# A change to a kernel

A Trainium2 kernel in raw Bass. Each change is traced through the code before it is run; then its result is given, and at the end why.

## The inputs

From the reference program:

~~~python
D_MODEL = 1024
BATCH = 1
SEQ = 512
DEPTH = 2
N_MIXERS = 2
S5_GROUP = 16
S5_GROUPS = D_MODEL // S5_GROUP
S5_STATE = 64
N_HEADS = 16
HEAD_DIM = D_MODEL // N_HEADS
IDX_HEADS = 8
IDX_DIM = 64
TOPK_MAX = 256
Q_BLOCK = 128
ROPE_THETA = 10000.0
D_FF = ((8 * D_MODEL // 3 + 255) // 256) * 256
N_S5 = (DEPTH + 1) // 2
N_DSA = DEPTH // 2
DSA_PROJ = 3 * D_MODEL + IDX_HEADS * IDX_DIM + IDX_DIM + IDX_HEADS
EPS = 1e-6
DEPTH_2 = 1
HEAD_DIM_2 = 64
MEM_LEN = 256
NORM_EPS = 1e-6
NEG = -1e30
SCALE = HEAD_DIM_2 ** -0.5
A_HEADS = 4
A_CONFIGS = ((128, 1), (512, 4), (2048, 16))
B_HEADS = 4
SB_BLOCK = 128
C_HEADS = 4
C_KV_HEADS = 2
C_WINDOW = 128
D_HEADS = 4
MOBA_BLOCK = 256
MOBA_TOPK = 3
MOBA_QCHUNK = 16
BAND_BLOCK = 128
REL_BUCKETS = 32
REL_MAX_DIST = 2048
A_BIAS_LO = 0
C_BIAS_LO = A_HEADS
D_BIAS_LO = A_HEADS + C_HEADS
REL_HEADS = A_HEADS + C_HEADS + D_HEADS
X_HEADS = 4
X_HEAD_DIM = 64
X_W = X_HEADS * X_HEAD_DIM
X_SCALE = X_HEAD_DIM ** -0.5
def setup_inputs(seed=0):
    out = dict(first_inputs(seed))
    for name, value in second_inputs(seed + 1).items():
        if name != "x":
            out[name + "_2"] = value
    return out
def setup_inputs(seed=0):
    import zlib
    import numpy as np
    out = dict(_drawn_inputs(seed))
    spreads = {}
    factors = {'s5_lambda_re': 8.0,
     'dsa_q_norm': 8.0,
     'dsa_k_norm': 8.0,
     'g_mix_2': 3.471,
     'g_group_2': 4.552,
     'sinks_2': 8.0,
     'g_cross_2': 8.0,
     'g_mem_2': 8.0,
     'g_mlp_2': 4.118,
     'g_final_2': 2.745}
    for name, (base, spread) in spreads.items():
        noise = np.random.default_rng([zlib.crc32(name.encode()), seed]).standard_normal(out[name].shape)
        drawn = base * np.exp(spread * noise) if base else spread * noise
        out[name] = jnp.asarray(drawn.astype(out[name].dtype))
    for name, factor in factors.items():
        out[name] = (out[name] * factor).astype(out[name].dtype)
    return out
~~~

## The kernel

This version passes the check below. Parts that the changes do not touch are left out, as marked.

~~~python
from contextlib import ExitStack
import numpy as np
import concourse.bass as bass
from concourse import mybir
F32 = mybir.dt.float32
F32R = mybir.dt.float32r
I32 = mybir.dt.int32
ALU = mybir.AluOpType
ACT = mybir.ActivationFunctionType
AX = mybir.AxisListType
P = 128
S = 512
D = 1024
TB = S // P
KT = D // P
EPS = 1e-6
NEG = -1e30
BIG = 2.0 ** 100
G, GH, GP = 64, 16, 64
CH = P // GH
NC = S // CH
GB = P // GH
NB = G // GB
# ... lines 24 to 30 stand in the diff
TOPK = min(256, S // 4)
ROUNDS = TOPK // 8
DSA_W = 3 * D + NI * HD + HD + NI
FF = 2816
FT = FF // P
FF2 = 4096
MLP_PARTS = 2
MT = FF2 // P // MLP_PARTS
MEM = 256
NREL = 12
BUCKETS = 32
BIAS_W = S + P - 1
SLOT = 2048
GAINS = ["norm_mix0", "norm_mix1", "norm_ffn0", "norm_ffn1", "g_mix", "g_cross", "g_mem", "g_mlp", "g_group", "s5_d"]
def shape_constants():
    f = np.float32
    row, col = np.arange(P)[:, None], np.arange(P)[None, :]
    masks = np.stack([np.where(col <= row, 0, -NEG), col >= row, col < row], 1).astype(f)
    inv = f(10000.0) ** (-np.arange(0, HD, 2, dtype=f) / f(HD))
    ang = np.arange(S, dtype=f)[:, None] * inv[None, :]
    cos, sin = np.cos(ang).astype(f), np.sin(ang).astype(f)
    rope = np.stack([np.concatenate([cos, cos], 1), np.concatenate([-sin, sin], 1)])
    rope = np.ascontiguousarray(rope.reshape(2, TB, P, HD).transpose(2, 0, 1, 3))
    dist = np.arange(BIAS_W) - (P - 1)
    n = np.maximum(dist, 0)
    big = 16 + (np.log(np.maximum(n, 1).astype(f) / f(16)) / f(np.log(128.0)) * f(16)).astype(np.int32)
    bucket = np.where(n < 16, n, np.minimum(big, BUCKETS - 1))
    times = np.where(dist >= 0, (n <= 128).astype(int) + (n % 4 == 0) + (n % 16 == 0), 0)
    basis = np.zeros((BUCKETS + 3, BIAS_W), f)
    basis[bucket, np.arange(BIAS_W)] = 1
    basis[BUCKETS] = np.where(times > 0, np.log(np.maximum(times, 1)), NEG)
    basis[BUCKETS + 1] = np.where((dist >= 0) & (dist < 128), 0, NEG)
    basis[BUCKETS + 2] = np.where(dist >= 0, 0, NEG)
    pick = np.zeros((3, NREL), f)
    pick[np.arange(NREL) // 4, np.arange(NREL)] = 1
    sign = np.where(np.arange(P) < GP, 1, -1).astype(f)[:, None]
    swap = np.roll(np.eye(P, dtype=f), GP, 1)
    stack = np.tile(np.eye(GH, dtype=f), (P // GH, 1))
    rot = np.concatenate([sign * swap, -sign * swap, -swap, np.broadcast_to(np.arange(NC, dtype=f), (P, NC)), stack], 1)
    return {
        "c_rot": np.ascontiguousarray(rot), "c_ident": np.eye(P, dtype=f), "c_masks": masks, "c_rope": rope, "c_basis": basis, "c_pick": pick,
        "c_sign": np.concatenate([sign, -sign], 1),
    }
DN = 7
DN_HALF = 2
GLU_SLOT, GLU_SLOTS = 0, 8
FFN_SLOT = [8, 70]
FFN_RUN, FFN_DN = 8, 3
DSA_SLOT = 51
WO_SLOT = 66
HIN_SLOT = 113
VAB_SLOT = 115
VCD_SLOT = 123
HOUT_SLOT = 125
XQ_SLOT = 129
XO_SLOT = 130
MLP_SLOT = 131
MLP_RUN, MLP_DN, MLP_UP = 4, 4, 16
SLOTS = 175
FFN_TILE, HIN_TILE, XQ_TILE, MLP_TILE = [0, 22], 44, 52, 53
GLU_PANEL, DSA_PANEL, WO_PANEL, VAB_PANEL = 0, 4, 12, 14
VCD_PANEL, HOUT_PANEL, XO_PANEL, PANELS = 15, 16, 18, 20
FFN_CHUNK, MLP_CHUNK = [0, 3], 6
X_SOFT = 6 * KT
X_XQ = X_SOFT + 6
X_MEM = X_XQ + KT
X_MLP = X_MEM + 2
HIN_TILES = {"bq": (113, 44, 4, 768), "bk": (114, 45, 6, 1024), "aq": (117, 46, 0, 0), "ak": (118, 47, 2, 256), "cq": (119, 48, 8, 1536),
             "ck": (120, 49, 10, 1792), "dq": (121, 50, 12, 2048), "dk": (122, 51, 14, 2304)}
WOVEN = ["ak", "cq", "ck", "dq", "dk"]
def up_slot(g0, j, run, dns):
    return g0 + j + DN * sum(j > run * (c + 1) for c in range(dns))
def dn_first(g0, c, run, ups):
    return g0 + min(run * (c + 1) + 1, ups) + DN * c
DN_FIRST = [dn_first(g0, c, FFN_RUN, FT) for g0 in FFN_SLOT for c in range(FFN_DN)] + [
    dn_first(MLP_SLOT, c, MLP_RUN, MLP_UP) for c in range(MLP_DN)]
DN_TAILS = [FFN_CHUNK[0] + FFN_DN - 1, FFN_CHUNK[1] + FFN_DN - 1, MLP_CHUNK + MLP_DN - 1]
DN_PAIRS = [4, 4, 3, 4, 4, 3, 4, 4, 4, 4]
DN_WHOLE = [n - (cc in DN_TAILS) for cc, n in enumerate(DN_PAIRS)]
def raw_of(g):
# ... lines 111 to 127 left out
def program(nc, w, out):
    with ExitStack() as ctx:
# ... lines 130 to 172 left out
        PS = ctx.enter_context(nc.psum_tensor("PS", [P, 8, 512], F32))
# ... lines 174 to 314 left out
        s5_sq, s5_rstd, s5_u, s5_ut, s5_ut_sb = sem("s5_sq"), sem("s5_rstd"), sem("s5_u"), sem("s5_ut"), sem("s5_ut_sb")
# ... lines 316 to 320 left out
        s5_lag, s5_lag_sb, s5_zero = sem("s5_lag"), sem("s5_lag_sb"), sem("s5_zero")
        s5_taps = [sem("s5_taps0"), sem("s5_taps1")]
        s5_int, s5_int_sb, s5_v, s5_rot, s5_w, s5_cz, s5_x, s5_x_sb, s5_y, s5_gelu = (
            sem("s5_int"), sem("s5_int_sb"), sem("s5_v"), sem("s5_rot"), sem("s5_w"), sem("s5_cz"), sem("s5_x"), sem("s5_x_sb"),
# ... lines 325 to 343 left out
        mem_scale, mem_t, mem_t_sb, ld_kvw, kv_done, kv_sb, kv_out, ld_kv = (
            sem("mem_scale"), sem("mem_t"), sem("mem_t_sb"), sem("ld_kvw"), sem("kv_done"), sem("kv_sb"), sem("kv_out"), sem("ld_kv"))
# ... lines 346 to 405 left out
        def _(sp):
# ... lines 407 to 444 left out
            for j in range(4):
                for k in range(0, KT, 4):
# ... lines 447 to 449 left out
                    if g == 0:
# ... lines 451 to 457 left out
                        for b in range(NB):
                            if b == 0:
                                table_copy(0)
                            sp.wait_ge(s5_lag_sb, b + 1)
# ... lines 462 to 583 left out
        def _(pool):
# ... lines 585 to 654 left out
            pool.wait_ge(kv_done, 2)
# ... lines 656 to 761 left out
        def _(act):
# ... lines 763 to 783 left out
                act.activation(mem_junk[:, :], mem[:, m, :], ACT.Square, accum_out=ssq[:, 32 + m:33 + m]).then_inc(mem_sq, 1)
            act.wait_ge(s5_ang, 1)
            act.activation(small[:, 12, :], small[:, 11, :], ACT.Sin).then_inc(s5_sin, 1)
            act.activation(small[:, 13, :], small[:, 11, :], ACT.Sin, scale=0.5).then_inc(s5_sin, 1)
            act.wait_ge(ld_late, 16)
            act.wait_ge(mem_rstd, 1)
            for m in range(2):
                act.activation(mem_diag[:, m, :], ident[:, :], ACT.Copy, scale=rstd[:, 32 + m:33 + m]).then_inc(mem_scale, 1)
            def mem_turned(i):
                act.wait_ge(mem_t, i + 1)
                for q in range(2):
                    k = 2 * i + q
                    ins = act.activation(memT[:, k, :], PS[:, i, MEM * q:MEM * q + MEM], ACT.Copy, scale=gains[:, 6 * KT + k:6 * KT + k + 1])
                ins.then_inc(mem_t_sb, 1)
            for i in range(CQ):
                mem_turned(i)
                square(i, i + 1)
            def rows_scaled(first, last):
                act.wait_ge(s5_rstd, 1)
                for s in range(first, last):
                    of, at = slice(NC * (s // CQ), NC * (s // CQ) + NC), s % CQ
                    act.activation(u[:, :, s, :], xp[of, at, :].rearrange("p (g h) -> p g h", h=GH), ACT.Copy, scale=rstd[of, at:at + 1]).then_inc(s5_u, 1)
            rows_scaled(0, 2)
            act.wait_ge(s5_swap, 1)
            act.activation(b_s[:, 0:G // 2, :].rearrange("p g h -> p (g h)"), PS[:, 0, :], ACT.Copy)
            act.activation(b_s[:, G // 2:G, :].rearrange("p g h -> p (g h)"), PS[:, 1, :], ACT.Copy).then_inc(s5_bs, 1)
            rows_scaled(2, 3)
            act.wait_ge(s5_pw, 1)
            act.activation(pw_is[:, :, :], pw_i[:, :, :], ACT.Copy, scale=sign[:, 1:2]).then_inc(s5_pw_is, 1)
            def kv_copy(j):
                act.wait_ge(kv_done, j + 1)
                act.activation(kv_new[:, j, :], PS[:, 4 + 3 * j, :], ACT.Copy).then_inc(kv_sb, 1)
            def table(n):
                side, at = n // 2, G // TABS * (n % 2)
                rows, gs, of = slice(GP * side, GP * side + GP), slice(G // TABS * n, G // TABS * n + G // TABS), slice(at, at + G // TABS)
                act.wait_ge(s5_turns, 1)
                act.activation(tab_s[rows, gs, :], turns[rows, of, :], ACT.Sin, scale=6.283185)
                act.activation(turns[rows, of, :], turns[rows, of, :], ACT.Abs).then_inc(s5_cos, 1)
                act.wait_ge(s5_cos, 2 * n + 1)
                act.activation(tab_c[rows, gs, :], turns[rows, of, :], ACT.Sin, bias=quarter[rows, :], scale=-6.283185).then_inc(s5_cos, 1)
            rows_scaled(3, CH)
            def gelu(b):
                act.wait_ge(s5_y, b + 1)
                act.activation(y[:, b % 4, :, b // 4, :].rearrange("p t (g h) -> p g t h", h=GH),
                               PS[:, 6 + b % 2, :].rearrange("p (g t h) -> p g t h", t=CH, h=GH), ACT.Gelu_apprx_tanh).then_inc(s5_gelu, 1)
            def decay_out(b):
                if b >= 1:
                    act.wait_ge(s5_cz, b)
                act.activation(decay[:, :, 1:NC], r8[:, GB * b:GB * b + GB].unsqueeze(2).broadcast_to([P, GB, NC - 1]), ACT.Copy).then_inc(s5_dec, 1)
            def in_map_out(b):
                act.wait_ge(s5_int, b + 1)
                if b >= 1:
                    act.wait_ge(s5_v, b)
                act.activation(in_t[:, :, :, :], PS[:, 2:4, :].rearrange("p b (g r q) -> p (b g) r q", r=2, q=GP), ACT.Copy).then_inc(s5_int_sb, 1)
            def lag_out(b):
                act.wait_ge(s5_lag, b + 1)
                if b >= 2:
                    act.wait_ge(s5_taps[b % 2], 16 * CH * (b // 2))
                for q in range(4):
                    ins = act.activation(lag[b % 2][:, 2 * q:2 * q + 2, :, :].rearrange("p g t h -> p (g t h)"),
                                         PS[32 * q:32 * q + GH, b % 2, 0:2 * P], ACT.Copy)
                ins.then_inc(s5_lag_sb, 1)
            def states_out(b):
                act.wait_ge(s5_x, b + 1)
                if b >= 1:
                    act.wait_ge(s5_y, b)
                act.activation(states[:, :, :].rearrange("p g c -> p (g c)"), PS[:, 5, :], ACT.Copy).then_inc(s5_x_sb, 1)
            def round_slot(g):
                r = raw_of(g)
                act.wait_ge(w_raw[r % 2], 32 * (r // 2 + 1) + 32 * min(r // 2 + 1, GLU_SLOTS // 2))
                if g >= 2:
                    act.wait_ge(w_used, g - 1)
                act.activation(w_hi[:, g % 2, :], raw[:, r % 2, :], ACT.Copy).then_inc(w_rounded, 1)
            def turned_rows(first, last):
                for q in range(first, last):
                    act.wait_ge(s5_ut, q + 1)
                    act.activation(uT[:, GB * q:GB * q + GB, :].rearrange("p g c -> p (g c)"), PS[:, TURN_BANKS[q], :], ACT.Copy).then_inc(s5_ut_sb, 1)
            kv_copy(0)
            act.wait_ge(s5_u, CH)
            table(0)
# ... lines 864 to 871 stand in the diff
                if b == 0:
                    table(1)
                lag_out(b + 1)
                if b == 0:
                    turned_rows(U_EARLY, NB)
                if b == NB - 2:
                    act.wait_ge(s5_v, NB)
                    round_slot(0)
                states_out(b)
                decay_out(b + 1)
                if b + 2 < NB:
                    in_map_out(b + 2)
                if b + 2 < TABS:
                    table(b + 2)
                for done in ((), (0,), (1, 2))[b] if b < 3 else (b,) if b < NB - 2 else ():
                    gelu(done)
            def turn_hi(j0, n, gain=None, width=S, dst=xT_hi, view=None, banks=4, k0=0, order=range(KT), at=0):
                for n_th in range(k0, n):
                    k = order[n_th]
                    act.wait_ge(turned, turns_until(j0) + n_th + 1)
                    o, i = dst[:, k, 0:width], PS[:, (k + at) % banks, 0:width]
                    if view:
                        o, i = view(dst, k), turned_rows_of(PS, k)
                    act.activation(o, i, ACT.Copy, scale=1.0 if gain is None else gains[:, gain * KT + k:gain * KT + k + 1]).then_inc(x_hi_done, 1)
            def round_run(g0, n):
                for g in range(g0, g0 + n):
                    if g < SLOTS:
                        round_slot(g)
            def row_squares(count, tb, cols, at):
                if count:
                    act.wait_ge(row_sq, count)
                act.activation(sq_junk[:, 0:cols.stop - cols.start], x_res[:, tb, cols], ACT.Square, accum_out=ssq[:, at:at + 1]).then_inc(row_sq, 1)
            def norm_early(n, sem_x, value, cols=slice(0, 512)):
                for tb in range(TB):
                    act.wait_ge(sem_x, value - (TB - 1 - tb))
                    row_squares(2 * TB * n + tb, tb, cols, 8 + tb)
            def square_row(n, tb, sem_x, value, cols=slice(512, D)):
                act.wait_ge(sem_x, value - (TB - 1 - tb))
                row_squares(2 * TB * n + TB + tb, tb, cols, tb)
            def right_row(n, tb):
                act.wait_ge(row_rstd, TB * n + tb + 1)
                act.activation(x_n[:, tb, 512:D], x_res[:, tb, 512:D], ACT.Copy, scale=rstd[:, tb:tb + 1]).then_inc(norm_right, 1)
            def norm_sq(n, sem_x, value, cols=slice(512, D)):
                for tb in range(TB + 1):
                    if tb < TB:
                        square_row(n, tb, sem_x, value, cols)
                    if tb >= 1 and n < 6:
                        right_row(n, tb - 1)
            def half_hi(j0, gain, banks, i):
                act.wait_ge(turned, turns_until(j0) + i + 1)
                for q in range(2):
                    k, half = 2 * (i % 4) + q, slice(256 * (i // 4), 256 * (i // 4) + 256)
                    ins = act.activation(xT_hi[:, k, half], PS[:, banks[i], 256 * q:256 * q + 256], ACT.Copy,
                                         scale=gains[:, gain * KT + k:gain * KT + k + 1])
                ins.then_inc(x_hi_done, 1)
            def norm_halves(n, sem_x, value, j0, gain, banks, next_slot):
                for tb in range(3):
                    square_row(n, tb, sem_x, value)
                    if tb:
                        right_row(n, tb - 1)
                right_row(n, 2)
                for i in range(3):
                    half_hi(j0, gain, banks, i)
                square_row(n, 3, sem_x, value)
                half_hi(j0, gain, banks, 3)
                right_row(n, 3)
                round_run(next_slot, 1)
                for i in range(4, 8):
                    half_hi(j0, gain, banks, i)
            turn_hi(0, 2, view=chunk_view)
            gelu(NB - 2)
            states_out(NB - 1)
            turn_hi(0, 4, view=chunk_view, k0=2)
            gelu(NB - 1)
            turn_hi(0, 6, view=chunk_view, k0=4)
            round_run(1, 1)
            turn_hi(0, KT, view=chunk_view, k0=6)
            act.wait_ge(ld_res, 16)
            def glu_gate(e):
                j, tb = divmod(e, TB)
# ... lines 952 to 1366 left out
        def _(dve):
# ... lines 1368 to 1517 left out
            dve.wait_ge(kv_done, 2)
# ... lines 1519 to 2051 left out
        def _(pe):
# ... lines 2053 to 2075 left out
            kv_keys(0)
            pe.wait_ge(s5_bn, 1)
            pe.wait_ge(ld_rot, 16)
            for b in range(2):
                ins = mm(PS[:, b, :], rot[:, 2 * P:3 * P], b_n[:, 32 * b:32 * b + 32, :].rearrange("p g h -> p (g h)"), start=True, stop=True)
            ins.then_inc(s5_swap, 1)
            kv_keys(1).then_inc(kv_done, 1)
            def kv_values(m, ks=range(KT)):
                for k in ks:
                    ins = mm(PS[:, 7, MEM * m:MEM * m + MEM], memT[:, k, P * m:P * m + P], w_kv[:, 1, k, :], start=k == 0, stop=k == KT - 1)
                return ins
            pe.wait_ge(ld_kvv, 16)
            kv_values(0)
            def s5_out_at(b, side, g):
                return PS[GP * side:GP * side + GP, 6 + b % 2, P * g:P * g + P]
            def s5_out_taps(b):
                pe.wait_ge(s5_taps[b % 2], 16 * CH * (b // 2 + 1))
                tp = taps[(b + 1) % 2]
                if b >= 2:
                    pe.wait_ge(s5_gelu, b - 1)
                for g in range(GB // 2):
                    for side in range(2):
                        at = GB // 2 * side + g
                        mm(s5_out_at(b, side, g), uT[:, GB * b + at, :], tp[:, at, :, :].rearrange("p t h -> p (t h)"), start=g == 0, stop=False)
            def s5_out(b):
                pe.wait_ge(s5_x_sb, b + 1)
                for g in range(GB // 2):
                    for m in (out_re, out_im):
                        for side in range(2):
                            at = GB // 2 * side + g
                            ins = mm(s5_out_at(b, side, g), states[:, at, :], m[b % 3][:, at, :, :].rearrange("p t h -> p (t h)"),
                                     start=False, stop=m is out_im and g == GB // 2 - 1)
                ins.then_inc(s5_y, 1)
            def s5_in_turn(b):
                pe.wait_ge(s5_inw, b + 1)
                if b >= 1:
                    pe.wait_ge(s5_int_sb, b)
                for g in range(GB):
                    ins = tr(PS[:, 2 + g // 4, P * (g % 4):P * (g % 4) + P], in_w[:, g, :, :].rearrange("p s h -> p (s h)"), ident[:, :])
                ins.then_inc(s5_int, 1)
            def s5_lags(b):
                pe.wait_ge(s5_outa, b + 1)
                if b >= 2:
                    pe.wait_ge(s5_lag_sb, b - 1)
                pe.wait_ge(s5_skip, 1)
                def at(q, j):
                    return PS[32 * q:32 * q + GH, b % 2, P * j:P * j + P]
                for j in range(2):
                    for q in range(4):
                        g = GB * b + 2 * q + j
                        mm(at(q, j)[:, 0:GH], b_n[:, g, :], c_n[:, g, :], start=j == 0, stop=False)
                for m in (out_re, out_im):
                    for j in range(2):
                        for q in range(4):
                            mm(at(q, j)[:, GH:P], b_n[:, GB * b + 2 * q + j, :], m[b % 3][:, 2 * q + j, 0:CH - 1, :].rearrange("p t h -> p (t h)"),
                               start=False, stop=False)
                for q in range(4):
                    o = PS[32 * q:32 * q + GH, b % 2, 0:2 * P].rearrange("p (g n) -> p g n", n=P)[:, :, 0:GH]
                    ins = mm(o, skip[:, b, :], ident[:, 32 * q:32 * q + 32].rearrange("p (g h) -> p g h", h=GH), start=False, stop=True)
                ins.then_inc(s5_lag, 1)
            def s5_in(b):
                pe.wait_ge(s5_int_sb, b + 1)
                if b >= 1:
                    pe.wait_ge(s5_rot, b)
                for g in range(GB):
                    ins = mm(PS[:, 4, NC * g:NC * g + NC], in_t[:, g, :, :].rearrange("p r q -> p (r q)"), uT[:, GB * b + g, :], start=True, stop=True)
                ins.then_inc(s5_v, 1)
            def s5_rotate_in(b):
                pe.wait_ge(s5_rot, b + 1)
                bank = 5 if b < NB - 1 else 3
                if not SEEDED[b]:
                    mm(PS[:, bank, :], ident[:, :], v1[:, :, :].rearrange("p g c -> p (g c)"), start=True, stop=False)
                mm(PS[:, bank, :], rot[:, 0:P], v2[:, :, :].rearrange("p g c -> p (g c)"), start=False, stop=True,
                   skip_group_check=SEEDED[b]).then_inc(s5_w, 1)
            def s5_rotate_out(b):
                pe.wait_ge(s5_cz, b + 1)
                mm(PS[:, 5, :], rot[:, P:2 * P], sz[:, :, :].rearrange("p g c -> p (g c)"), start=False, stop=True,
                   skip_group_check=True).then_inc(s5_x, 1)
            def u_turn(first, last):
                for q in range(first, last):
# ... lines 2156 to 2173 stand in the diff
            def s5_turn(i):
                pe.wait_ge(s5_gelu, i + 5)
                if i >= 2:
                    pe.wait_ge(x_lo_done, 2 * i - 2)
                for t in range(CH):
                    ins = tr(PS[:, 2 * (i % 2) + t // 4, P * (t % 4):P * (t % 4) + P], y[:, i, t, :, :].rearrange("p b n -> p (b n)"), ident[:, :])
                ins.then_inc(turned, 2)
            for b in range(NB - 1):
                if b + 2 == NB:
                    s5_lags(b + 1)
                s5_rotate_in(b)
                s5_in(b + 1)
# ... lines 2186 to 2192 stand in the diff
                    s5_in_turn(b + 2)
                else:
                    pe.wait_ge(s5_lag_sb, NB)
                    s5_turn(0)
                s5_rotate_out(b)
                if b == 0:
                    pe.wait_ge(s5_ut_sb, NB)
                if b + 2 == NB:
                    s5_rotate_in(b + 1)
                s5_out_taps(b)
                s5_out(b)
            s5_rotate_out(NB - 1)
            s5_turn(1)
            s5_out_taps(NB - 1)
            s5_out(NB - 1)
            s5_turn(2)
            def last_turn(tb):
                if tb == 0:
                    s5_turn(3)
            def three(o, wgt_hi, wgt_lo, x_hi, x_lo, weights_stay, first, last, onto=False):
                for n, (a, c) in enumerate(((wgt_hi, x_hi), (wgt_lo, x_hi), (wgt_hi, x_lo))):
                    ins = mm(o, a if weights_stay else c, c if weights_stay else a,
                             start=first and n == 0, stop=last and n == 2, skip_group_check=onto)
                return ins
            def n_slot(g, par, ni, ks, hi, lo, first, last, n=512, tbs=TB, inc=1, turns=None, after=None, past=0):
                pe.wait_ge(w_split, raw_of(g) + 1)
                for tb in range(tbs):
                    if turns is not None:
                        pe.wait_ge(x_lo_done, turns[tb])
                    if first:
                        pe.wait_ge(n_free, (ni - past) * TB + (tb + 1))
                    for j, k in enumerate(ks):
                        cols = slice(n * j, n * j + n)
                        ins = three(PS[:, 4 + tb, 0:n], w_hi[:, par, cols], w_lo[:, par, cols],
                                    hi[:, k, P * tb:P * tb + P], lo[:, k, P * tb:P * tb + P], False,
                                    first and j == 0, last and j == len(ks) - 1)
                    if tb == tbs - 1:
                        ins.then_inc(w_used, 1)
                    elif last:
                        ins.then_inc(n_ready, inc)
                    if after is not None:
                        after(tbs * last + tb)
            def t_slot(g, par, ti, pair, hi, lo, width=S, step=(2 * P, P), turns=None, after=None):
                pe.wait_ge(w_split, raw_of(g) + 1)
                pe.wait_ge(t_free, ti + 1)
                def tile(t, k):
                    at = step[0] * k + step[1] * t
                    cols = slice(at, at + P)
                    ins = three(PS[:, 2 * pair + t, 0:width], w_hi[:, par, cols], w_lo[:, par, cols],
                                hi[:, k, 0:width], lo[:, k, 0:width], True, k == 0, k == KT - 1)
                    if k == KT - 1:
                        ins.then_inc(w_used if t else t_first, 1)
                if turns is None:
                    for t in range(2):
                        for k in range(KT):
                            tile(t, k)
                            if after is not None and k % 4 == 3:
                                after(2 * t + k // 4)
                    return
                if after is not None:
                    for k in range(KT):
                        pe.wait_ge(x_lo_done, turns - KT + k + 1)
                        tile(0, k)
                    for k in range(KT):
                        tile(1, k)
                        after(k)
                    return
                for k in range(KT):
                    pe.wait_ge(x_lo_done, turns - KT + k + 1)
                    tile(0, k)
                    if k == 1:
                        tile(1, 0)
                    if k >= 1:
                        tile(1, k)
            def half_turn(n, tb, banks, j0, freed=None):
                pe.wait_ge(norm_left, TB * n + tb + 1)
                pe.wait_ge(norm_right, TB * n + tb + 1)
                if freed is not None and tb == 2:
                    pe.wait_ge(*freed)
                for i in range(4):
# ... lines 2273 to 2731 left out
~~~

## The check

Each version is built for the chip and then run in the instruction-level simulator with its race detector on. The run must end, and the outputs must be finite and agree with the reference within bounds. A version can fail by a data race, a semaphore race, a deadlock, NaN or inf, wrong values, a read of memory that it has not written, or a refusal by the build. The simulator fills memory that was never written with NaN and refuses most reads of bytes that still belong to an earlier tile.

## Change 1, to the kernel above

~~~diff
--- before.py
+++ after.py
@@ -24,7 +24,7 @@
 TABS = 4
 SEEDED = [0 < b < NB - 1 for b in range(NB)]
 CQ = CH // 2
-TURN_BANKS, U_EARLY = [5, 1, 6, 2, 3, 0, 7, 6], 5
+TURN_BANKS, U_EARLY = [5, 1, 6, 0, 2, 3, 7, 6], 5
 HD = 64
 NH = 16
 NI = 8
@@ -864,8 +864,8 @@
             turned_rows(0, 1)
             in_map_out(0)
             turned_rows(1, U_EARLY)
+            decay_out(0)
             lag_out(0)
-            decay_out(0)
             in_map_out(1)
             kv_copy(1)
             for b in range(NB - 1):
@@ -2156,18 +2156,19 @@
                     for g in range(GB):
                         ins = tr(PS[:, TURN_BANKS[q], NC * g:NC * g + NC], u[:, GB * q + g, :, :].rearrange("p t h -> p (t h)"), id64)
                     ins.then_inc(s5_ut, 1)
-            kv_values(1, range(KT // 2))
+            kv_values(1, range(KT - 2))
             pe.wait_ge(s5_u, CH)
             pe.wait_ge(s5_bs, 1)
-            u_turn(0, 3)
-            kv_values(1, range(KT // 2, KT)).then_inc(kv_done, 1)
+            u_turn(0, 4)
+            kv_values(1, (KT - 2,))
             s5_in_turn(0)
-            pe.wait_ge(s5_int_sb, 1)
-            u_turn(3, U_EARLY)
+            kv_values(1, (KT - 1,)).then_inc(kv_done, 1)
             pe.wait_ge(kv_sb, 1)
             pe.wait_ge(s5_ut_sb, 1)
             s5_in(0)
+            u_turn(4, U_EARLY)
             pe.wait_ge(ld_c, 16 * 2)
+            pe.wait_ge(s5_ut_sb, 4)
             s5_lags(0)
             pe.wait_ge(s5_ut_sb, U_EARLY)
             s5_in_turn(1)
@@ -2186,7 +2187,7 @@
                 if b + 2 < NB:
                     s5_lags(b + 1)
                 if b == 0:
-                    pe.wait_ge(s5_lag_sb, 1)
+                    pe.wait_ge(s5_int_sb, 2)
                     pe.wait_ge(kv_sb, 2)
                     u_turn(U_EARLY, NB)
                 if b + 2 < NB:
~~~

### Trace

1. The diff, hunk by hunk.
 - `TURN_BANKS` goes from [5,1,6,2,3,0,7,6] to [5,1,6,0,2,3,7,6], and `U_EARLY` stays 5. Both `u_turn` (TensorE writes) and `turned_rows` (ScalarE reads) index it.
 - ScalarE: `decay_out(0)` now precedes `lag_out(0)`. It touches `decay`, `r8` and `s5_dec`.
 - TensorE prologue: `kv_values(1, ...)` (bank 7) is cut as k 0..5, 6, 7. `u_turn(0, 4)` replaces `u_turn(0, 3)`, and `u_turn(4, 5)` moves after `s5_in(0)`. The kv_done increment moves behind `s5_in_turn(0)`. The explicit wait on `s5_int_sb` 1 goes and a wait on `s5_ut_sb` 4 arrives.
 - TensorE loop, b == 0: `wait_ge(s5_lag_sb, 1)` becomes `wait_ge(s5_int_sb, 2)` in front of `u_turn(5, 8)`.

2. Sizes. GB = 128//16 = 8, NB = 8, CH = 8, NC = 64. One `u_turn` step writes 8 blocks of 64 fp32 columns, which is a full 512-column bank. `s5_in_turn` writes `PS[:, 2 + g // 4, ...]`: g 0..3 in bank 2, g 4..7 in bank 3, 128 columns each. `s5_lags(b)` uses bank b%2, columns 0..255. `s5_in` uses bank 4.

3. `u_turn(0, 4)` writes banks 5, 1, 6, 0. Is bank 0 free at q = 3? ScalarE reads banks 0 and 1 into `b_s`, and the second copy increments `s5_bs`. `pe.wait_ge(s5_bs, 1)` stands before the turns. The ScalarE queue is strict FIFO, so the bank 0 copy precedes the signalling one, as do the earlier `mem_turned` reads. Bank 1 had the same release before. Bank 0 is clean here.

4. The split of `kv_values(1)`. `start=k == 0` and `stop=k == KT - 1` fall on the first and last pieces. Pieces (6,) and (7,) are legal iterables. Between them TensorE writes banks 5, 1, 6, 0 and then 2, 3, never 7, so no start flag clears the open group's bits. The Trainium skill's PSUM page confines a start flag's clearing to the output's own bank. The sum over k 0..7 is complete before kv_done reaches 2.

5. Can the later kv_done hang? `s5_in_turn(0)` waits `s5_inw` 1 and now precedes kv_done 2. Both `pool.wait_ge(kv_done, 2)` and `dve.wait_ge(kv_done, 2)` exist, and the producers of `s5_inw` are in left-out lines. If the first `in_w` came after such a wait there would be a cycle. The printed lines do not show one. On ScalarE, `in_map_out(0)` needs only s5_int 1, and `kv_copy(1)` stands after `in_map_out(1)`, so it blocks nothing that piece (7,) needs.

6. `s5_in(0)` writes bank 4 after `kv_sb` 1, and reads `in_t` after its own `pe.wait_ge(s5_int_sb, b + 1)`, which is 1. It reads `uT` block 0 after `s5_ut_sb` 1. Then `u_turn(4, 5)` writes bank 2. The ScalarE copy of banks 2 and 3 by `in_map_out(0)` is already awaited inside `s5_in(0)`, so dropping the explicit wait costs nothing.

7. `s5_lags(0)` writes bank 0, where q = 3 was turned. ScalarE runs `turned_rows(0, 1)`, `in_map_out(0)`, `turned_rows(1, 5)`, so `s5_ut_sb` 4 means q = 3 has been read. `s5_in_turn(1)` writes bank 2, where q = 4 was turned; the `s5_ut_sb` 5 wait before it covers that. Bank 3 held only the first in-map, covered by `s5_int_sb` 1.

8. `decay_out(0)` before `lag_out(0)`. For b = 0 it has no wait and reads `r8` columns 0..7. Previously the wait on `s5_lag` 1 preceded it, through `s5_outa`. Now s5_pw, s5_turns, s5_int 1 and s5_ut precede it. The lines that write `r8` and first touch `decay` are left out, so this stays open and carries no verdict.

9. Loop at b = 0 on TensorE. `s5_rotate_in(0)` writes bank 5, whose q = 0 read is covered by ut_sb 5. `s5_in(1)` waits `s5_int_sb` 2 and writes bank 4. `s5_lags(1)` writes bank 1, whose q = 1 read is also covered. Then come waits on `s5_int_sb` 2 and `kv_sb` 2, and `u_turn(5, 8)` writes bank 3 (q = 5), bank 7 (q = 6), bank 6 (q = 7). Bank 3 last held in-map 1, which `s5_int_sb` 2 releases; bank 7 is released by `kv_sb` 2; bank 6's q = 2 read by ut_sb 5. The writes themselves are in order.

10. Who writes bank 3 next, and is the q = 5 read finished? The next statement is `s5_in_turn(b + 2)` = `s5_in_turn(2)`. It waits `s5_inw` 3 and `s5_int_sb` 2, then writes banks 2 and 3. The reader is ScalarE's `turned_rows(5, 8)` in its own b = 0 trip, after `table(1)` and `lag_out(1)`: it waits `s5_ut` 6, copies `PS[:, 3, :]` to `uT`, and increments `s5_ut_sb` to 6. TensorE's wait for that, `pe.wait_ge(s5_ut_sb, NB)`, stands after `s5_rotate_out(0)`, hence after `s5_in_turn(2)`.

11. Can another edge close it? `s5_int_sb` 2 comes from `in_map_out(1)`, before the loop on ScalarE, so it says nothing of q = 5. `s5_inw` 3 signals that `in_w` for b = 2 is filled; its fill is in left-out lines, and only an explicit dependence on `s5_ut_sb` 6 or on ScalarE work after it would order the read. ScalarE's next items are q = 6, q = 7 and `states_out(0)`, which needs `s5_x` 1 from a rotate issued after this very turn. Nothing printed supplies the edge.

12. With the old table q = 5 sat in bank 0, whose next writer is `s5_lags(2)` in trip b = 1, after the ut_sb 8 wait. Banks 7 and 6 are next written by the `s5_out_taps` calls, also after that wait. Only bank 3 lost its guard. The PSUM page of the Trainium skill treats a TensorE write against a ScalarE read of one bank and quadrant as a collision, so even non-overlapping columns would matter; here 4 × 128 columns cover the bank.

13. Weighing. The unguarded overwrite of bank 3 by `s5_in_turn(2)` against the ScalarE read of turn q = 5 follows from printed lines whatever the timing. The kv_done cycle and the `r8` order are only possible, through unseen lines. The forecast is a report of unordered PSUM accesses, ahead of any wrong value in `uT` block 5.

Verdict before the run: it fails with a data race (chance of passing: 6 in 100).

### Result

The version failed with a data race.

~~~text
PsumBankConflict: PSUM bank conflict (core 0): Activation READ(PS) and the earlier PE WRITE(PS) both use PSUM bank 3, partitions 0-31, and nothing orders them: the earlier instruction is PE instruction #211 and engine Activation is only synchronized with PE instructions through #190.
Prior Instruction I-7865 :  PE Matmult out=[dt.float32@PS_set+1536:[[4096, 128], [1, 128]]] in=[dt.float32@ident_set:[[128, 128], [1, 128]], dt.float32@in_w_69_set+512:[[1024, 128], [1, 128]]] start_tensor_calc=True stop_tensor_calc=True is_transpose=True tile_size=(128, 128) tile_position=(0, 0) 
Current Instruction I-1672 : ACT Activation wait:S[s5_ut]>=6 out=[dt.float32@uT_62_set+2560:[[4096, 128], [1, 512]]] in=[dt.float32@PS_set+1536:[[4096, 128], [1, 512]], 0, 1, 0] func=ActivationFunctionType.Copy  update:S[s5_ut_sb]++1
~~~

## Trying a fix

Step 10 found this fault. Output offset 1536 is bank 3 and `in_w` offset 512 is g = 4 of `s5_in_turn(2)`, PE #211; `uT` offset 2560 is block 5, read after `s5_ut` 6. That read must precede the overwrite, so TensorE needs `s5_ut_sb` 6 first.

~~~diff
--- before.py
+++ after.py
@@ -2191,4 +2191,5 @@
                     pe.wait_ge(kv_sb, 2)
                     u_turn(U_EARLY, NB)
+                    pe.wait_ge(s5_ut_sb, U_EARLY + 1)
                 if b + 2 < NB:
                     s5_in_turn(b + 2)
~~~

The wait puts the ScalarE copy of bank 3 before `s5_in_turn(2)`. It should not deadlock: the copy needs `lag_out(1)` and turn 5, both fed by TensorE work issued earlier. Banks 7 and 6 keep the later wait for `s5_ut_sb` 8. The run already got past `kv_done` 2 and `decay_out(0)`, which lowers those risks; an ordering fault in later left-out lines remains possible. Chance of passing: 90 in 100.

The patched version passed the check.

The pass confirms that a wait for `s5_ut_sb` 6 orders the bank 3 read before `s5_in_turn(2)`; the patched version was not run on a chip. It cures the fault and keeps every line of the change. The wait also holds the g = 0..3 transposes into bank 2, which do not need it. Another place is the table: q = 5 back in bank 0, not run on its own here.

## Why change 1 failed

The deciding rule is in the Trainium skill's page "PSUM — Partial Sum Buffer": accesses of different engines to one bank and quadrant need ordering. Before the change, q = 5 sat in bank 0, whose next writer stands behind the wait for `s5_ut_sb` 8, and q = 4, in bank 3, was covered by the wait for 5. On a chip the write could replace unread data or collide, so harm is possible (not run).

The trace in hindsight. The forecast was right. Steps 10 to 12 decided it. Step 7 is false in "Bank 3 held only the first in-map": `mem_turned(3)` had read memory turns from bank 3 earlier; the finding is untouched. Steps 5, 8 and 11 rested on left-out lines. The patched version keeps the late kv_done and the early `decay_out(0)`, so in the simulator neither doubt is a fault. The message confirms that `s5_inw` 3 does not order the q = 5 read before the overwrite.

To carry over. When a table moves a turned block to another PSUM bank, find that bank's next writer as well as its last reader, and check that the new block's read is ordered before that writer, by a wait for that read or by a chain of other waits that implies it.
